# A change to a kernel

A Trainium2 kernel in raw Bass. Each change is traced through the code before it is run; then its result is given, and at the end why.

## The inputs

From the reference program:

~~~python
D_MODEL = 1024
BATCH = 1
SEQ = 256
DEPTH = 1
MLA_HEADS = 8
MLA_NOPE = 64
MLA_ROPE = 32
MLA_QK = MLA_NOPE + MLA_ROPE
MLA_V = 64
MLA_W = MLA_HEADS * MLA_V
MLA_Q_RANK = 256
MLA_KV_RANK = 128
ROPE_THETA = 10000.0
Q_BLOCK = 128
RWKV_HEADS = 8
RWKV_N = 64
RWKV_W = RWKV_HEADS * RWKV_N
DECAY_LORA = 64
AAA_LORA = 64
GATE_LORA = 128
MIX_W = MLA_W + RWKV_W
MLA_IN = MLA_Q_RANK + MLA_KV_RANK + MLA_ROPE
RWKV_IN = 3 * RWKV_W + DECAY_LORA + AAA_LORA + GATE_LORA
IN_W = MLA_IN + RWKV_IN
N_GROUPS = 4
EXPERTS_PER_GROUP = 8
N_EXPERTS = N_GROUPS * EXPERTS_PER_GROUP
TOP_K = 2
D_EXPERT = 256
NORM_EPS = 1e-6
LNX_EPS = 64e-5
DEPTH_2 = 2
D_PLE = 256
D_POOL = 512
D_CONV = D_MODEL - D_POOL
POOL_WINDOWS = (2, 4, 8, 16)
N_POOL_GROUPS = len(POOL_WINDOWS)
POOL_GROUP_DIM = D_POOL // N_POOL_GROUPS
CONV_WIDTH = 31
D_IN_PROJ = D_POOL + 2 * D_CONV
D_FF_DENSE = 2816
N_EXPERTS_2 = 8
D_FF_EXPERT = 3584
N_DENSE = (DEPTH_2 + 1) // 2
N_MOE = DEPTH_2 // 2
LN_EPS = 1e-5
def setup_inputs(seed=0):
    out = dict(first_inputs(seed))
    for name, value in second_inputs(seed + 1).items():
        if name != "x":
            out[name + "_2"] = value
    return out
def setup_inputs(seed=0):
    import zlib
    import numpy as np
    out = dict(_drawn_inputs(seed))
    spreads = {}
    factors = {'g_cq': 39.512,
     'rw_k_k': 44.671,
     'rw_k_a': 3.895,
     'rw_lnx_g': 7.944,
     'rw_lnx_b': 34.814,
     'b_group': 39.959,
     'b_expert': 22.173,
     'pool_scale_2': 5.848,
     'conv_b_2': 6.229,
     'conv_ln_g_2': 21.887,
     'conv_ln_b_2': 24.998,
     'g_kn': 16.512,
     'g_ckv': 3.293,
     'g_qn': 3.153,
     'g_mla_out': 6.902,
     'g_ffn': 4.526}
    for name, (base, spread) in spreads.items():
        noise = np.random.default_rng([zlib.crc32(name.encode()), seed]).standard_normal(out[name].shape)
        drawn = base * np.exp(spread * noise) if base else spread * noise
        out[name] = __import__('jax').numpy.asarray(drawn.astype(out[name].dtype))
    for name, factor in factors.items():
        out[name] = (out[name] * factor).astype(out[name].dtype)
    return out
~~~

## The kernel

This version passes the check below. Parts that the changes do not touch are left out, as marked.

~~~python
from contextlib import ExitStack
import numpy as np
import concourse.bass as bass
from concourse import mybir
F32 = mybir.dt.float32
I32 = mybir.dt.int32
U32 = mybir.dt.uint32
ALU = mybir.AluOpType
ACT = mybir.ActivationFunctionType
AX_X = mybir.AxisListType.X
RMAX = bass.bass_isa.ReduceOp.max
P = 128
D = 1024
S = 256
TT = S // P
KD = D // P
# ... lines 17 to 39 left out
NPC = D_POOL // P
# ... lines 41 to 43 left out
E2, F2 = 8, 3584
CAP2 = 128
SMALL = CAP2 // 2
# ... lines 47 to 55 left out
PLACE = 4096
PLACES = 7
HALFP = PLACE // 2
# ... lines 59 to 61 left out
        self.sem = sem
# ... lines 63 to 150 left out
def build(nc, x, positions, g_mix, w_in, g_cq, w_uq, g_ckv, w_uk, w_uv, g_qn, g_kn, g_mla_out, rw_mu, rw_w0, rw_w2,
# ... lines 152 to 155 left out
    with ExitStack() as ctx:
        def sb(name, shape, dtype=F32):
            return ctx.enter_context(nc.sbuf_tensor(name, shape, dtype))
        def sem(name):
            return ctx.enter_context(nc.semaphore(name))
        def steps(name):
            return Steps(sem(name), STEPS[name])
# ... lines 163 to 166 left out
        work = sb("work", [P, 14368])
# ... lines 168 to 170 left out
        before = sb("before", [P, P])
        iota = sb("iota", [P, P])
        iota_q = sb("iota_q", [P, P])
# ... lines 174 to 183 left out
        ps = ctx.enter_context(nc.psum_tensor("ps", [P, 8, 512], F32))
        def cut(base, at, *shape):
            n = int(np.prod(shape))
            v = base[:, at:at + n]
            names = "abcde"[:len(shape)]
            if len(shape) == 1:
                return v
            return v.rearrange(f"p ({' '.join(names)}) -> p {' '.join(names)}", **dict(zip(names[1:], shape[1:])))
        def spread(v, axis, n):
            v = v.unsqueeze(axis)
            return v.to_broadcast([*v.shape[:axis], n, *v.shape[axis + 1:]])
# ... lines 195 to 256 left out
        def tiny(*shape):
            at = at_small[0]
# ... lines 259 to 268 left out
        ld_x, ld_rows, ld_front, ld_gain = sem("ld_x"), sem("ld_rows"), sem("ld_front"), sem("ld_gain")
        ld_win = [sem(f"ld_win_{k}") for k in range(KD)]
        ld_uq, ld_woa, ld_wob = sem("ld_uq"), sem("ld_woa"), sem("ld_wob")
        out_written, gate_ready = sem("out_written"), sem("gate_ready")
        pool_step, act_step, dve_step = sem("pool_step"), sem("act_step"), sem("dve_step")
        consts = steps("consts")
        pe_f, act_f, dve_f = steps("pe_front"), steps("act_front"), steps("dve_front")
        ga_sel = cut(work, 0, TT, P)
        sc_sel = cut(work, 256, TT, P)
        sc_T = cut(work, 512, TT, P)
        xg = cut(work, 768, KD, P)
        hs = cut(work, 1792, 2, 512)
        hh = cut(work, 2816, 2, 512)
# ... lines 282 to 288 stand in the diff
        RT = 7480
        at_rt = [RT]
        def rt(*shape):
            at = at_rt[0]
            at_rt[0] += int(np.prod(shape))
            return cut(work, at, *shape)
        glog, elog, gtop, etop = rt(2, 8), rt(2, E1), rt(2, 8), rt(2, 8)
        gtop_i, etop_i = rt(2, 8), rt(2, 8)
        gsel, esel = rt(2), rt(2, 2)
        g_one, e_one = rt(2, NG), rt(2, 2, 8)
        in_group, spread_g = rt(2, 8), rt(2, NG, 8)
        diffs, w2 = rt(2, 5), rt(2, 2)
        gp = rt(2)
# ... lines 302 to 311 stand in the diff
        wg_sb = cut(rtr, 0, KD, NG)
        we_sb = cut(rtr, KD * NG, KD, E1)
        bg_sb = cut(rtr, KD * (NG + E1), NG)
        be_sb = cut(rtr, KD * (NG + E1) + NG, E1)
        w_router = cut(rtr, KD * (NG + E1) + NG + E1, KD, E2)
        up = cut(work, 0, NPC, 16 + S)
# ... lines 318 to 324 left out
        TILE, TAPS, WX = P // 4, CW // 4 + 1, S + CW - 3
# ... lines 326 to 341 left out
        ld_rtr, ld_conv, ld_pool, ld_lnp, ld_p = sem("ld_rtr"), sem("ld_conv"), sem("ld_pool"), sem("ld_lnp"), sem("ld_p")
        m1 = {k: steps(f"moe1_{k}") for k in ("pe", "act", "dve")}
        piece1 = [sem(f"piece1_{n}") for n in range(HALVES)]
        used1 = sem("used1")
        q_sel, q_gath, q_xg, q_scT, q_silu, q_hid, q_hT, q_hTs, q_yg, q_scat, q_add, q_turn = (
            sem("q_" + n) for n in ("sel", "gathered", "xg", "scT", "silu", "hidden", "hT", "hTs", "yg", "scattered", "added",
                                    "turned"))
        landed = [sem(f"landed_{n}") for n in range(PLACES)]
        used = sem("used")
        bl = {k: steps(f"block2_{k}") for k in ("pe", "act", "dve")}
        e_sel, e_gath, e_xg, e_scT, e_turn, e_silu, e_hid, e_hT, e_hTs, e_yg, e_scat, e_add = (
            sem("e_" + n) for n in ("sel", "gathered", "xg", "scT", "turned", "silu", "hidden", "hT", "hTs", "yg", "scattered", "added"))
        w_silu, w_hid, w_hT, w_hTs, n_silu, n_hid, n_hT, n_hTs, p_sel, p_gath, p_xg, p_scT, p_turn, p_yg, p_scat, p_add = (
            sem(n) for n in ("w_silu", "w_hidden", "w_hT", "w_hTs", "n_silu", "n_hidden", "n_hT", "n_hTs", "p_sel", "p_gathered",
                             "p_xg", "p_scT", "p_turned", "p_yg", "p_scattered", "p_added"))
        p_sel_w = sem("p_sel_w")
        more_done1, more_done2 = sem("more_done1"), sem("more_done2")
        q_sel_w, q_shift, e_sel_w, e_shift = sem("q_sel_w"), sem("q_shift"), sem("e_sel_w"), sem("e_shift")
        ld_gate_w, ld_ple_w = sem("ld_gate_w"), sem("ld_ple_w")
        ld_shift = [sem(f"ld_shift_{jj}") for jj in range(2)]
        EARLY = 2
        def feat_bank(i):
            return (4, 6, 2, 4, 5, 6, 7)[i]
        NQ = E1 // 4
        UNITS = F2 // 512
        UD = [512] * (FD // 512) + [FD % 512]
        def half_place(i):
            return (i + 2) % HALVES
        def place(n):
            at = (n + 1) % PLACES * PLACE
# ... lines 372 to 383 left out
        MIX = [("in", 1), ("in", 2), ("in", 0), ("pw", 0), ("out", 0), ("out", 1)]
# ... lines 385 to 390 left out
        MOE0 = MIX1 + len(MIX)
        PLE1 = MOE0 + E2 * len(MOE)
        def read(n):
            return used, n + 1
# ... lines 395 to 400 stand in the diff
                PAIR += [(m, what, u) for m in range(2) for what in ("w1", "w3")]
            if u > 0:
                PAIR += [(m, "w2", u - 1) for m in range(2)]
        assert len(PAIR) == 2 * len(MOE)
        def read_pair(m, what, u):
            return MOE0 + PAIR.index((m, what, u)) + 1
# ... lines 407 to 413 left out
        def _(sp):
# ... lines 415 to 426 left out
            def quad(q, first, it):
                for i in range(HALVES):
                    j = i % 4
                    at = half_place(i) * HALFP
# ... lines 431 to 456 left out
            def piece(n, src, slot_free=True):
                if n >= PLACES:
                    sp.wait_ge(used, n - PLACES + 1)
# ... lines 460 to 467 left out
                sp.dma_start(dst, src).then_inc(landed[(n + 1) % PLACES], 16)
# ... lines 469 to 507 left out
            def expert_piece(n, at, what, u):
# ... lines 509 to 516 left out
                sp.dma_start(dst, src).then_inc(landed[(n + 1) % PLACES], 16)
# ... lines 518 to 520 left out
            for i, (m, what, u) in enumerate(PAIR):
                n = MOE0 + i
                sp.wait_ge(used, n - PLACES + 1)
# ... lines 524 to 527 left out
            with sp.Fori(1, PAIRS) as p:
                both = [ranked(v[:, bass.ds(p, 1)]) for v in (wide_i, narrow_i)]
                for i, (m, what, u) in enumerate(PAIR):
                    n = MOE0 + i
                    sp.wait_ge(used, p * len(PAIR) + (n - PLACES + 1))
                    expert_piece(n, both[m], what, u)
            extra2 = sp.value_load(over_i[0:1, 0:1], min_val=0, max_val=S // CAP2 - 1)
            with sp.If(extra2 > 0):
                with sp.Fori(E2, 2 * E2) as e:
                    at = ranked(order_i[0:1, bass.ds(e - E2, 1)])
                    for i, (what, u) in enumerate(MOE):
                        n = MOE0 + i
                        sp.wait_ge(used, e * len(MOE) + (n - PLACES + 1))
# ... lines 541 to 543 left out
            for a in range(3):
                n = PLE1 + a
                sp.wait_ge(used, n - PLACES + 1)
# ... lines 547 to 554 left out
        def _(pool):
            count = [0]
            def link(ins):
                count[0] += 1
                ins.then_inc(pool_step, 1)
                pool.wait_ge(pool_step, count[0])
# ... lines 561 to 636 left out
        def _(act):
            count = [0]
            def link(ins):
                count[0] += 1
                ins.then_inc(act_step, 1)
                act.wait_ge(act_step, count[0])
# ... lines 643 to 790 left out
            def quad_act(it):
                act.wait_ge(q_turn, it + 1)
                act.activation(sc_T, ps[:, 3, 256:512].rearrange("p (t n) -> p t n", t=TT), ACT.Copy).then_inc(q_scT, 1)
                act.wait_ge(used1, it * HALVES + 8)
                act.activation(hs[:, 0, 0:F1], ps[:, 2, 0:F1], ACT.Silu).then_inc(q_silu, 1)
                act.wait_ge(used1, it * HALVES + 12)
                act.activation(yg.rearrange("p (b n) -> p b n", b=2), ps[:, 4:6, :], ACT.Copy).then_inc(q_yg, 1)
# ... lines 798 to 854 left out
            for u in range(len(UD)):
                for t in range(TT):
                    act.wait_ge(*(bp(f"up {u}") if t == 0 else read_dense("w3", u)))
                    if u > 0:
                        act.wait_ge(*bd(f"hidden {u - 1} {t}"))
                    ba.raise_by(act.activation(hs[:, t, 0:UD[u]], ps[:, t, 0:UD[u]], ACT.Silu), f"silu {u} {t}")
            tail_act(0)
            mixer_act(1)
            turned_x(1, "ffn 1")
            for t in range(TT):
# ... lines 865 to 891 stand in the diff
                    b = u % 2
                    act.wait_ge(used, it * len(MOE) + read_moe("w1", u))
                    if u >= 2:
                        act.wait_ge(e_hid, e * UNITS + (u - 1))
                    act.activation(hs[:, b, :], ps[:, b, :], ACT.Silu).then_inc(e_silu, 1)
                    if u == 2:
                        act.wait_ge(e_turn, e + 1)
# ... lines 899 to 907 stand in the diff
                    expert_act(e)
            tail_act(1)
        @block.tensor
        def _(pe):
# ... lines 912 to 954 left out
            for i in range(NF // 2):
                if i >= EARLY:
                    features(i)
                if i == 2:
                    pe.wait_ge(*dve_f("c normed"))
                    pe.wait_ge(*act_f("c 1"))
                    for t in range(TT):
                        for j in range(3):
                            at = (j % 2) * S + t * P
# ... lines 964 to 1081 left out
            for n in range(len(LVL)):
# ... lines 1083 to 1096 left out
                if n == 1:
                    pe.wait_ge(*act_f("akv 1"))
                    for c in range(NCH - 1):
                        half = slice(N * (c % 2), N * (c % 2) + N)
                        for h in range(2 * J):
                            par, j = h // J, h % J
                            at = ((c // 2) * J + j) * N
# ... lines 1104 to 1211 left out
            def quad_pe(it):
# ... lines 1213 to 1222 left out
                for n in range(2):
                    for j in range(4):
                        pe.wait_ge(piece1[half_place(4 * n + j)], (it + 1) * 16)
                    for k in range(KD):
                        for j in range(4):
                            at = half_place(4 * n + j) * HALFP
                            ins = mm(ps[32 * j:32 * j + 32, 2, n * F1:(n + 1) * F1], xg[:, k, 32 * j:32 * j + 32],
                                     ring[:, at + k * F1:at + (k + 1) * F1], start=(k == 0), stop=(k == KD - 1),
                                     tile_position=(0, 32 * j))
# ... lines 1232 to 1239 left out
                for n in range(2):
                    for c in range(2):
                        for j in range(4):
                            at = half_place(8 + j) * HALFP + c * D + n * 512
# ... lines 1244 to 1262 left out
            def has(n):
                pe.wait_ge(landed[(n + 1) % PLACES], 16 * (n // PLACES + 1))
            def mixer_pe(l, n0):
# ... lines 1266 to 1285 left out
                for i in range(NPC):
# ... lines 1287 to 1290 left out
                    else:
                        ins.then_inc(used, 2)
# ... lines 1293 to 1295 left out
                ins.then_inc(used, 1)
                pe.wait_ge(*ba(f"gate {l} {NPC - 1}"))
                for jj in range(2):
                    pe.wait_ge(ld_shift[jj], 16 * 16 * (l + 1))
                    for i in range(TAPS):
                        for g in range(4):
                            ins = mm(ps[TILE * g:TILE * (g + 1), 0, jj * S:(jj + 1) * S], tap_w[:, g, i, jj, :],
                                     by_tap[:, jj, g, 4 * i:4 * i + S], start=(i == 0), stop=(i == TAPS - 1),
                                     tile_position=(0, TILE * g))
# ... lines 1305 to 1332 left out
                pe.wait_ge(*ba(f"silu {l}"))
# ... lines 1334 to 1338 left out
                ins.then_inc(used, 1)
# ... lines 1340 to 1342 left out
                for t in range(TT):
# ... lines 1344 to 1346 left out
                    else:
                        ins.then_inc(used, 2)
            def ple_pe(l, n0, last):
# ... lines 1350 to 1368 left out
                else:
                    ins.then_inc(used, 1)
# ... lines 1371 to 1376 left out
                for t in range(TT):
# ... lines 1378 to 1385 left out
                    else:
                        ins.then_inc(used, 2)
# ... lines 1388 to 1390 left out
            def dense_down(u, t):
                n_c = UD[u] // P
# ... lines 1393 to 1395 left out
                pe.wait_ge(*bd(f"hT {u} {t}"))
# ... lines 1397 to 1401 left out
                if t == 1:
                    ins.then_inc(used, 1)
            def dense_turn(u, t):
                n_c = UD[u] // P
# ... lines 1406 to 1411 left out
            for u in range(len(UD)):
# ... lines 1413 to 1415 left out
                for t in range(TT):
                    if u > 0:
                        pe.wait_ge(*ba(f"silu {u - 1} {t}"))
# ... lines 1419 to 1421 left out
                    if t == 1:
                        ins.then_inc(used, 1)
# ... lines 1424 to 1430 left out
                    else:
                        ins.then_inc(used, 1)
# ... lines 1433 to 1444 left out
            def pair_gather(p, step):
                if step == 0:
                    pe.wait_ge(p_sel, 2 * p + 1)
                else:
# ... lines 1449 to 1492 stand in the diff
                    if m == 1:
# ... lines 1494 to 1541 stand in the diff
                        turn_hidden(0, u)
                        if not last:
                            pair_gather(p + 1, 0)
                    down(1, u - 1)
                    if u == 2:
                        pe.wait_ge(p_add, 4 * p + 5)
                        for m, of in enumerate((sc_sel, sc_n)):
                            for t in range(TT):
                                ins = turn_(ps[:, 7, m * S + t * P:m * S + (t + 1) * P], of[:, t, :], ident[:, :])
                        ins.then_inc(p_turn, 1)
                turn_hidden(1, UNITS - 1)
# ... lines 1553 to 1560 stand in the diff
                for k in range(KD):
                    for t in range(TT):
                        ins = mm(ps[:, 6 + k // 4, (k % 4) * P:(k % 4 + 1) * P], by_chunk(xn[:, t, :])[:, k, :], ga_sel[:, t, :],
                                 start=(t == 0), stop=(t == TT - 1))
# ... lines 1565 to 1574 left out
            def expert_pe(e):
                it, n9 = e + E2, e + 1
                pe.wait_ge(e_xg, n9)
                def has_piece(what, u):
                    n = MOE0 + MOE.index((what, u))
                    pe.wait_ge(landed[(n + 1) % PLACES], it * (16 * len(MOE) // PLACES) + 16 * (n // PLACES + 1))
                    return place(n)
                def rows_of(what, u, bank):
# ... lines 1583 to 1585 left out
                    ins.then_inc(used, 1)
                def turn_hidden(u):
                    pe.wait_ge(e_hid, e * UNITS + (u + 1))
# ... lines 1589 to 1591 left out
                def down(u):
                    w = has_piece("w2", u).rearrange("p (c n) -> p c n", c=4)
                    pe.wait_ge(e_hTs, e * UNITS + (u + 1))
# ... lines 1595 to 1598 left out
                    ins.then_inc(used, 1)
                for u in range(UNITS):
# ... lines 1601 to 1610 left out
                    if u == 2:
                        pe.wait_ge(e_add, 2 * n9)
                        for t in range(TT):
                            ins = turn_(ps[:, 6, t * P:(t + 1) * P], sc_sel[:, t, :], ident[:, :])
                        ins.then_inc(e_turn, 1)
# ... lines 1616 to 1628 stand in the diff
                with pe.Fori(0, E2) as e:
                    expert_pe(e)
                pe.wait_ge(e_xg, E2 + 1)
                for t in range(TT):
# ... lines 1633 to 1636 left out
        def _(dve):
            count = [0]
            tt, ts, stt, red, rec, cp = (dve.tensor_tensor, dve.tensor_scalar, dve.scalar_tensor_tensor, dve.tensor_reduce,
                                         dve.reciprocal, dve.tensor_copy)
            def link(ins):
                count[0] += 1
                ins.then_inc(dve_step, 1)
                dve.wait_ge(dve_step, count[0])
# ... lines 1645 to 1824 left out
            first, second = slice(0, N), slice(N, P)
# ... lines 1826 to 1849 left out
            def centre(t):
                y_h, mean_h, _ = heads_of(t)
# ... lines 1852 to 1854 left out
            def variance(t):
                _, _, var_h = heads_of(t)
# ... lines 1857 to 1859 left out
            def gated(t):
                y_h, _, var_h = heads_of(t)
# ... lines 1862 to 1956 left out
            def quad_dve(q, it, shifted=None):
# ... lines 1958 to 1962 left out
                dve.tensor_tensor(sel4, spread(iota_q[:, :].rearrange("p (j s) -> p j s", j=4), 1, TT),
                                  spread(slot[:, :, k4], 3, CAP1), ALU.is_equal).then_inc(q_sel_w, 1)
# ... lines 1965 to 1971 left out
                dve.tensor_tensor(hh[:, 0, 0:F1], hs[:, 0, 0:F1], ps[:, 2, F1:2 * F1], ALU.mult).then_inc(q_hid, 1)
                dve.wait_ge(q_hT, it + 1)
                dve.tensor_copy(hT[:, 0:2, :], ps[:, 3, 0:2 * P].rearrange("p (c s) -> p c s", c=2)).then_inc(q_hTs, 1)
# ... lines 1975 to 1981 left out
            with dve.If(extra > 0):
                with dve.Fori(1, extra + 1) as r:
                    dve.tensor_scalar(slot[:, :, :], slot[:, :, :], -float(CAP1), None, ALU.add).then_inc(q_shift, 1)
# ... lines 1985 to 2067 left out
            for u in range(len(UD)):
                for t in range(TT):
                    dve.wait_ge(*ba(f"silu {u} {t}"))
                    mark(bd, tt(hh[:, t, 0:UD[u]], hs[:, t, 0:UD[u]], ps[:, 2, 0:UD[u]], ALU.mult), f"hidden {u} {t}")
                    dve.wait_ge(*bp(f"hT {u} {t}"))
                    n_c = UD[u] // P
# ... lines 2074 to 2076 left out
                x_t = x_sb[:, t, :].rearrange("p (b n) -> p b n", b=2)
                ins = stt(x_t, x_t, ALPHA, ps[:, 4 + 2 * t:6 + 2 * t, :], ALU.mult, ALU.add)
                if t == 0:
                    link(ins)
            mark(bd, ins, "ffn 0")
# ... lines 2082 to 2092 stand in the diff
            top_two(bd, ba, in_group, 0)
            mark(bd, tt(mask[:, :, 0:E2], e_one[:, :, 0, :], e_one[:, :, 1, :], ALU.add), "mask")
            link(tt(e_one, e_one, spread(w2, 3, 8), ALU.mult))
            link(tt(comb[:, :, 0:E2], e_one[:, :, 0, :], e_one[:, :, 1, :], ALU.add))
            dve.wait_ge(*bp("places"))
            link(stt(slot_of[:, :, 0:E2], stage_ps(E2), 1.0, mask[:, :, 0:E2], ALU.add, ALU.mult))
            link(ts(slot[:, :, 0:E2], slot_of[:, :, 0:E2], -1.0, None, ALU.add))
            dve.memset(yg, 0.0).then_inc(p_yg, 1)
# ... lines 2101 to 2113 stand in the diff
            link(tt(outranks, spread(key, 1, E2), spread(key, 2, E2), ALU.is_gt))
            link(red(rank_e, outranks, AX_X, ALU.add))
            link(tt(one_of, spread(rank_e, 1, E2), spread(rank_of, 2, E2), ALU.is_equal))
            link(tt(weighed, one_of, spread(iota[:, 0:E2], 1, E2), ALU.mult))
            link(red(key, weighed, AX_X, ALU.add))
            link(cp(order_i[:, :], key))
            link(tt(weighed, one_of, spread(counts, 1, E2), ALU.mult))
            link(red(count_of, weighed, AX_X, ALU.add))
            link(tt(count_of, count_of, cap_of, ALU.is_gt))
            link(red(over, count_of, AX_X, ALU.max))
            mark(bd, cp(over_i[:, :], over), "over")
# ... lines 2125 to 2195 stand in the diff
                dve.tensor_tensor(ga_sel, spread(iota[:, :], 1, TT), slot_of[:, :, k].to_broadcast([P, TT, P]),
                                  ALU.is_equal).then_inc(e_sel_w, 1)
                dve.wait_ge(e_sel_w, n)
                dve.tensor_tensor(sc_sel, ga_sel, comb_of[:, :, k].to_broadcast([P, TT, P]), ALU.mult).then_inc(e_sel, 1)
            def take_x(n):
                dve.wait_ge(e_gath, n)
                dve.tensor_copy(xg[:, :, :].rearrange("p (b k) s -> p b (k s)", b=2), ps[:, 6:8, :]).then_inc(e_xg, 1)
# ... lines 2203 to 2206 left out
            def expert_dve(e):
                it, n9 = e + E2, e + 1
                k_next = bass.ds(dve.snap(e + 1), 1)
                for u in range(UNITS):
                    b = u % 2
                    dve.wait_ge(used, it * len(MOE) + read_moe("w3", u))
                    dve.wait_ge(e_silu, e * UNITS + (u + 1))
                    dve.tensor_tensor(hh[:, b, :], hs[:, b, :], ps[:, 2, :], ALU.mult).then_inc(e_hid, 1)
# ... lines 2215 to 2218 left out
                    dve.wait_ge(e_hT, e * UNITS + (u + 1))
                    dve.tensor_copy(hT[:, :, :].rearrange("p c s -> p (c s)"), ps[:, 3, :]).then_inc(e_hTs, 1)
# ... lines 2221 to 2226 left out
            with dve.If(extra2 > 0):
                dve.wait_ge(p_add, 4 * (PAIRS + 1) + 1)
                dve.tensor_tensor(slot_of[:, :, 0:E2], slot_of[:, :, 0:E2], spread(cap_of, 1, TT), ALU.subtract).then_inc(e_shift, 1)
# ... lines 2230 to 2239 left out
            dve.wait_ge(p_add, 4 * (PAIRS + 1) + 1)
# ... lines 2241 to 2261 left out
~~~

## The check

Each version is built for the chip and then run in the instruction-level simulator with its race detector on. The run must end, and the outputs must be finite and agree with the reference within bounds. A version can fail by a data race, a semaphore race, a deadlock, NaN or inf, wrong values, a read of memory that it has not written, or a refusal by the build. The simulator fills memory that was never written with NaN and refuses most reads of bytes that still belong to an earlier tile.

## Change 1, to the kernel above

~~~diff
--- before.py
+++ after.py
@@ -282,7 +282,7 @@
         hT = cut(work, 3840, 4, P)
         yg = cut(work, 4352, D)
         ga_n, sc_n, scT_n = (cut(work, at, TT, P) for at in (5376, 5632, 5888))
-        xg_n = cut(work, 6144, KD, SMALL)
+        xg_n = cut(work, 6144, KD * SMALL)
         hT_n = cut(work, 6656, 2, P)
         yg_n = cut(work, 6912, 512)
         hs_n, hh_n = cut(work, 2304, 256), cut(work, 3328, 256)
@@ -302,10 +302,11 @@
         comb8, mask8 = rt(2, 8), rt(2, 8)
         comb, mask, slot = rt(2, E1), rt(2, E1), rt(2, E1)
         over, over8 = rt(1), rt(8)
-        key, rank_e, rank_of, rev8, cap_of, up_of, count_of = (rt(E2) for _ in range(7))
+        key, rank_e, rank_of, rev8, cap_of, count_of = (rt(E2) for _ in range(6))
         outranks, one_of, weighed = rt(E2, E2), rt(E2, E2), rt(E2, E2)
         weighed2 = rt(2, E2, E2)
-        slot_of, slot_hi, comb_of = rt(2, E2 + 1), rt(2, E2 + 1), rt(2, E2 + 1)
+        slot_of, comb_of = rt(2, E2 + 1), rt(2, E2 + 1)
+        iota_h = rt(2, SMALL)
         over_i = sb("over_i", [P, 1], I32)
         order_i = sb("order_i", [P, E2], I32)
         rtr = sb("rtr", [P, KD * (NG + E1) + NG + E1 + KD * E2])
@@ -395,6 +396,8 @@
         def read_moe(what, u):
             return MOE0 + MOE.index((what, u)) + 1
         PAIRS = E2 // 2
+        WIDTHS = ((CAP2, SMALL), (CAP2, SMALL // 2), (CAP2, SMALL), (SMALL, SMALL))
+        NARROW_RANKS = (6, 7, 5, 4)
         PAIR = []
         for u in range(UNITS + 1):
             if u < UNITS:
@@ -865,27 +868,29 @@
                 ba.raise_by(act.activation(xn[:, t, :], x_sb[:, t, :], ACT.Copy), f"x kept {t}")
             act.wait_ge(*bd("diffs"))
             ba.raise_by(act.activation(diffs, diffs, ACT.Exp), "exp")
-            def pair_act(p, width):
+            def pair_act(p):
+                widths = WIDTHS[p]
+                f_of = [512 * w // P for w in widths]
                 for u in range(UNITS):
                     for m, (silu, hid) in enumerate(((w_silu, w_hid), (n_silu, n_hid))):
-                        up = "w1" if m == 0 and width == 512 else "w3"
-                        act.wait_ge(used, p * len(PAIR) + read_pair(m, up, u))
+                        act.wait_ge(used, p * len(PAIR) + read_pair(m, "w1" if widths[m] == P else "w3", u))
                         if u > 0:
                             act.wait_ge(hid, p * UNITS + u)
-                        f = width if m == 0 else 256
-                        act.activation(hs[:, 0, 0:f] if m == 0 else hs_n, ps[:, 2 * m, 0:f], ACT.Silu).then_inc(silu, 1)
+                        f = f_of[m]
+                        act.activation(hs[:, 0, 0:f] if m == 0 else hs_n[:, 0:f], ps[:, 2 * m, 0:f], ACT.Silu).then_inc(silu, 1)
                     if u == 2:
                         act.wait_ge(p_turn, p + 1)
                         for m, to in enumerate((sc_T, scT_n)):
                             act.activation(to, ps[:, 7, m * S:(m + 1) * S].rearrange("p (t n) -> p t n", t=TT),
                                            ACT.Copy).then_inc(p_scT, 1)
                 act.wait_ge(used, p * len(PAIR) + read_pair(0, "w2", UNITS - 1))
-                if width == 512:
+                if widths[0] == P:
                     act.activation(yg.rearrange("p (b n) -> p b n", b=2), ps[:, 4:6, :], ACT.Copy).then_inc(p_yg, 1)
                 else:
                     act.activation(yg[:, 0:512], ps[:, 4, :], ACT.Copy).then_inc(p_yg, 1)
                 act.wait_ge(used, p * len(PAIR) + read_pair(1, "w2", UNITS - 1))
-                act.activation(yg_n, ps[:, 6, :], ACT.Copy).then_inc(p_yg, 1)
+                y = D * widths[1] // P
+                act.activation(yg_n[:, 0:y], ps[:, 6, 0:y], ACT.Copy).then_inc(p_yg, 1)
             def expert_act(e):
                 it = e + E2
                 for u in range(UNITS):
@@ -899,9 +904,8 @@
                         act.activation(sc_T, ps[:, 6, 0:2 * P].rearrange("p (t n) -> p t n", t=TT), ACT.Copy).then_inc(e_scT, 1)
                 act.wait_ge(used, it * len(MOE) + read_moe("w2", UNITS - 1))
                 act.activation(yg.rearrange("p (b n) -> p b n", b=2), ps[:, 4:6, :], ACT.Copy).then_inc(e_yg, 1)
-            with act.Fori(0, PAIRS - 1) as p:
-                pair_act(p, 512)
-            pair_act(PAIRS - 1, 256)
+            for p in range(PAIRS):
+                pair_act(p)
             extra2 = act.value_load(over_i[0:1, 0:1], min_val=0, max_val=S // CAP2 - 1)
             with act.If(extra2 > 0):
                 with act.Fori(0, E2) as e:
@@ -1449,44 +1453,52 @@
                     if step == 2:
                         pe.wait_ge(p_sel, 2 * p + 2)
                     pe.wait_ge(p_xg, 3 * p + step)
-                n, of, ks = (SMALL, ga_n, range(KD)) if step == 2 else (P, ga_sel, range(4 * step, 4 * step + 4))
+                n, of, ks = (WIDTHS[p][1], ga_n, range(KD)) if step == 2 else (P, ga_sel, range(4 * step, 4 * step + 4))
                 for i, k in enumerate(ks):
                     for t in range(TT):
                         ins = mm(ps[:, 7, i * n:(i + 1) * n], by_chunk(xn[:, t, :])[:, k, :], of[:, t, 0:n],
                                  start=(t == 0), stop=(t == TT - 1))
                 ins.then_inc(p_gath, 1)
-            def pair_scatter(p, step, wide):
+            def pair_scatter(p, step):
                 if step == 0:
                     pe.wait_ge(p_scT, 2 * p + 2)
                     pe.wait_ge(p_yg, 2 * p + 2)
                 else:
                     pe.wait_ge(p_add, 4 * p + (step + 1))
                 t, n = step // 2, step % 2
-                half = slice(SMALL * n, SMALL * (n + 1))
-                if wide:
+                widths = WIDTHS[max(p - 1, 0)]
+                if widths[0] == P:
                     mm(ps[:, 7, :], sc_T[:, t, :], yg[:, n * 512:(n + 1) * 512], start=True, stop=False)
                 else:
+                    half = slice(SMALL * n, SMALL * (n + 1))
                     mm(ps[:, 7, :], sc_T[half, t, :], yg[half, 0:512], start=True, stop=False)
-                mm(ps[:, 7, :], scT_n[half, t, :], yg_n[half, :], start=False, stop=True).then_inc(p_scat, 1)
-            def pair_pe(p, wide, last):
+                w, parts = widths[1], SMALL // widths[1]
+                for j in range(parts):
+                    at = slice(w * (parts * n + j), w * (parts * n + j + 1))
+                    y = 512 // parts
+                    ins = mm(ps[:, 7, j * y:(j + 1) * y], scT_n[at, t, :], yg_n[at, 0:y], start=False, stop=(j == parts - 1))
+                ins.then_inc(p_scat, 1)
+            def pair_pe(p):
+                widths, last = WIDTHS[p], p == PAIRS - 1
                 hid, hTs, hT_done = (w_hid, n_hid), (w_hTs, n_hTs), (w_hT, n_hT)
-                pe.wait_ge(p_xg, 3 * p + 3)
+                pe.wait_ge(p_xg, 3 * p + 2)
                 def has_piece(m, what, u):
-                    n = MOE0 + PAIR.index((m, what, u))
-                    pe.wait_ge(landed[(n + 1) % PLACES], p * (16 * len(PAIR) // PLACES) + 16 * (n // PLACES + 1))
+                    n = MOE0 + p * len(PAIR) + PAIR.index((m, what, u))
+                    has(n)
                     return place(n)
                 def rows_of(m, what, u):
                     w = chunked(has_piece(m, what, u), 512)
-                    up_side = what == "w3"
+                    n = widths[m]
+                    parts, up_side = P // n, what == "w3"
+                    f = 512 // parts
                     for k in range(KD):
-                        if m == 0 and wide:
+                        if parts == 1:
                             ins = mm(ps[:, int(up_side), :], xg[:, k, :], w[:, k, :], start=(k == 0), stop=(k == KD - 1))
                             continue
-                        for j in range(2):
-                            half = slice(SMALL * j, SMALL * (j + 1))
-                            of = xg[:, k, half] if m == 0 else xg_n[:, k, :]
-                            ins = mm(ps[half, 2 * m, 256 * up_side:256 * up_side + 256], of, w[:, k, 256 * j:256 * j + 256],
-                                     start=(k == 0), stop=(k == KD - 1), tile_position=(0, SMALL * j))
+                        for j in range(parts):
+                            of = xg[:, k, n * j:n * (j + 1)] if m == 0 else cut(xg_n, 0, KD, n)[:, k, :]
+                            ins = mm(ps[n * j:n * (j + 1), 2 * m, 256 * up_side:256 * up_side + f], of, w[:, k, f * j:f * (j + 1)],
+                                     start=(k == 0), stop=(k == KD - 1), tile_position=(0, n * j))
                     ins.then_inc(used, 1)
                 def turn_hidden(m, u):
                     pe.wait_ge(hid[m], p * UNITS + (u + 1))
@@ -1494,48 +1506,52 @@
                         pe.wait_ge(w_hTs, p * UNITS + (u + 1))
                     elif u == UNITS - 1:
                         pe.wait_ge(n_hTs, p * UNITS + u)
-                    n_c = 4 if m == 0 and wide else 2
-                    of = hh[:, 0, 0:n_c * P] if m == 0 else hh_n
-                    for c in range(n_c):
+                    of = hh[:, 0, :] if m == 0 else hh_n
+                    for c in range(4 * widths[m] // P):
                         ins = turn_(ps[:, 3, c * P:(c + 1) * P], of[:, c * P:(c + 1) * P], ident[:, :])
                     ins.then_inc(hT_done[m], 1)
                 def down(m, u):
                     w = has_piece(m, "w2", u).rearrange("p (c n) -> p c n", c=4)
                     pe.wait_ge(hTs[m], p * UNITS + (u + 1))
                     first, final = u == 0, u == UNITS - 1
-                    if m == 0 and wide:
-                        for n in range(2):
+                    n, of = widths[m], hT if m == 0 else hT_n
+                    parts = P // n
+                    per = 4 // parts
+                    if parts == 1:
+                        for b in range(2):
                             for c in range(4):
-                                ins = mm(ps[:, 4 + n, :], hT[:, c, :], w[:, c, n * 512:(n + 1) * 512], start=(first and c == 0),
+                                ins = mm(ps[:, 4 + b, :], hT[:, c, :], w[:, c, b * 512:(b + 1) * 512], start=(first and c == 0),
                                          stop=(final and c == 3))
                     else:
-                        of = hT if m == 0 else hT_n
+                        y = D // parts
                         for c in range(4):
-                            for n in range(2):
-                                half = slice(SMALL * n, SMALL * (n + 1))
-                                ins = mm(ps[half, 4 + 2 * m, :], of[:, c % 2, SMALL * (c // 2):SMALL * (c // 2 + 1)],
-                                         w[:, c, n * 512:(n + 1) * 512], start=(first and c == 0), stop=(final and c == 3),
-                                         tile_position=(0, SMALL * n))
+                            for j in range(parts):
+                                ins = mm(ps[n * j:n * (j + 1), 4 + 2 * m, 0:y], of[:, c % per, n * (c // per):n * (c // per + 1)],
+                                         w[:, c, j * y:(j + 1) * y], start=(first and c == 0), stop=(final and c == 3),
+                                         tile_position=(0, n * j))
                     ins.then_inc(used, 1)
                 for u in range(UNITS):
                     if u > 0:
-                        pe.wait_ge(*((w_silu if wide else w_hid), p * UNITS + u))
+                        pe.wait_ge(*((w_silu if widths[0] == P else w_hid), p * UNITS + u))
                     rows_of(0, "w1", u)
                     if u == 0:
-                        pair_scatter(p, 0, True)
+                        pair_gather(p, 2)
                     else:
+                        if u == 1:
+                            pair_scatter(p, 3)
                         turn_hidden(0, u - 1)
                     rows_of(0, "w3", u)
                     if u == 0:
-                        pair_scatter(p, 1, True)
+                        pe.wait_ge(p_xg, 3 * p + 3)
+                        pair_scatter(p, 0)
                     else:
                         turn_hidden(1, u - 1)
                     rows_of(1, "w1", u)
                     if u == 0:
-                        pair_scatter(p, 2, True)
+                        pair_scatter(p, 1)
                     rows_of(1, "w3", u)
                     if u == 0:
-                        pair_scatter(p, 3, True)
+                        pair_scatter(p, 2)
                         continue
                     down(0, u - 1)
                     if u == UNITS - 1:
@@ -1553,8 +1569,6 @@
                 if not last:
                     pair_gather(p + 1, 1)
                 down(0, UNITS - 1)
-                if not last:
-                    pair_gather(p + 1, 2)
                 down(1, UNITS - 1)
             def gather(n):
                 pe.wait_ge(e_sel, n)
@@ -1616,13 +1630,12 @@
                 gather(n9 + 1)
                 turn_hidden(UNITS - 1)
                 down(UNITS - 1)
-            for step in range(3):
+            for step in range(2):
                 pair_gather(0, step)
-            with pe.Fori(0, PAIRS - 1) as p:
-                pair_pe(p, True, False)
-            pair_pe(PAIRS - 1, False, True)
+            for p in range(PAIRS):
+                pair_pe(p)
             for step in range(4):
-                pair_scatter(PAIRS, step, False)
+                pair_scatter(PAIRS, step)
             extra2 = pe.value_load(over_i[0:1, 0:1], min_val=0, max_val=S // CAP2 - 1)
             with pe.If(extra2 > 0):
                 gather(1)
@@ -2082,11 +2095,12 @@
             tail_dve(0)
             mixer_dve(1)
             link(ts(rev8, iota[:, 0:E2], -1.0, float(E2 - 1), ALU.mult, ALU.add))
-            link(cp(rank_of[:, 0:PAIRS], iota[:, 0:PAIRS]))
-            link(ts(rank_of[:, PAIRS:], iota[:, PAIRS:E2], -1.0, float(E2 - 1 + PAIRS), ALU.mult, ALU.add))
-            link(dve.memset(cap_of, float(SMALL)))
-            link(dve.memset(cap_of[:, 0:PAIRS - 1], float(CAP2)))
-            link(ts(up_of, cap_of, -1.0, float(CAP2), ALU.mult, ALU.add))
+            for m in range(2):
+                link(cp(iota_h[:, m, :], iota[:, 0:SMALL]))
+                for p in range(PAIRS):
+                    at = slice(m * PAIRS + p, m * PAIRS + p + 1)
+                    link(dve.memset(rank_of[:, at], float(NARROW_RANKS[p] if m else p)))
+                    link(dve.memset(cap_of[:, at], float(WIDTHS[p][m])))
             dve.wait_ge(*bp("logits"))
             link(cp(in_group, ps[:, 4:6, 8:8 + E2]))
             link(dve.memset(diffs[:, :, 0:4], 0.0))
@@ -2101,13 +2115,14 @@
             dve.memset(yg_n, 0.0).then_inc(p_yg, 1)
             dve.memset(sc_T, 0.0).then_inc(p_scT, 1)
             dve.memset(scT_n, 0.0).then_inc(p_scT, 1)
-            def pair_select(of, lo, hi, weight, to, count_w):
-                for half, slots_of in ((slice(0, SMALL), lo), (slice(SMALL, P), hi)):
-                    dve.tensor_tensor(of[:, :, half], spread(iota[:, half], 1, TT), slots_of.to_broadcast([P, TT, SMALL]),
-                                      ALU.is_equal).then_inc(p_sel_w, 1)
-                dve.wait_ge(p_sel_w, count_w)
-                dve.tensor_tensor(to, of, weight.to_broadcast([P, TT, P]), ALU.mult).then_inc(p_sel, 1)
-            pair_select(ga_sel, slot[:, :, 0:1], slot[:, :, 0:1], comb[:, :, 0:1], sc_sel, 2)
+            def pair_select(m, p, slots_of, weights):
+                width = WIDTHS[p][m]
+                names = iota[:, :] if width == P else iota_h.rearrange("p a n -> p (a n)") if width == SMALL else iota_q[:, :]
+                of, to = (ga_sel, ga_n)[m], (sc_sel, sc_n)[m]
+                dve.tensor_tensor(of, spread(names, 1, TT), slots_of.to_broadcast([P, TT, P]), ALU.is_equal).then_inc(p_sel_w, 1)
+                dve.wait_ge(p_sel_w, 2 * p + m + 1)
+                dve.tensor_tensor(to, of, weights.to_broadcast([P, TT, P]), ALU.mult).then_inc(p_sel, 1)
+            pair_select(0, 0, slot[:, :, 0:1], comb[:, :, 0:1])
             counts = ps[:, 6, 2 * E2:3 * E2]
             link(stt(key, counts, float(E2), rev8, ALU.mult, ALU.add))
             link(dve.memset(key[:, 0:1], 1.0e6))
@@ -2125,71 +2140,67 @@
             def by_rank(to, of):
                 link(tt(weighed2, spread(of, 2, E2), spread(one_of, 1, TT), ALU.mult))
                 link(red(to, weighed2, AX_X, ALU.add))
-            by_rank(slot_of[:, :, 0:E2], slot[:, :, 0:E2])
-            by_rank(comb_of[:, :, 0:E2], comb[:, :, 0:E2])
-            link(tt(slot_hi[:, :, 0:E2], slot_of[:, :, 0:E2], spread(up_of, 1, TT), ALU.add))
-            for v, empty in ((slot_of, -1.0), (slot_hi, -1.0), (comb_of, 0.0)):
-                link(dve.memset(v[:, :, E2:E2 + 1], empty))
             def take(p, step):
                 dve.wait_ge(p_gath, 3 * p + (step + 1))
-                to = (xg[:, 0:4, :], xg[:, 4:8, :], xg_n)[step]
-                dve.tensor_copy(to.rearrange("p k s -> p (k s)"), ps[:, 7, :]).then_inc(p_xg, 1)
+                n = 512 if step < 2 else KD * WIDTHS[p][1]
+                to = xg[:, 4 * step:4 * step + 4, :].rearrange("p k s -> p (k s)") if step < 2 else xg_n[:, 0:n]
+                dve.tensor_copy(to, ps[:, 7, 0:n]).then_inc(p_xg, 1)
             def pair_add(p, step):
                 dve.wait_ge(p_scat, 4 * p + (step + 1))
                 dve.wait_ge(p_add, 4 * p + (step + 1))
                 t, n = step // 2, step % 2
                 x_t = x_sb[:, t, n * 512:(n + 1) * 512]
                 dve.tensor_tensor(x_t, x_t, ps[:, 7, :], ALU.add).then_inc(p_add, 1)
-            def product(p, m, u, width):
+            def product(p, m, u):
                 dve.wait_ge(used, p * len(PAIR) + read_pair(m, "w3", u))
                 dve.wait_ge((w_silu, n_silu)[m], p * UNITS + (u + 1))
-                if m == 0 and width == 512:
-                    dve.tensor_tensor(hh[:, 0, :], hs[:, 0, :], ps[:, 1, :], ALU.mult).then_inc(w_hid, 1)
-                elif m == 0:
-                    dve.tensor_tensor(hh[:, 0, 0:256], hs[:, 0, 0:256], ps[:, 0, 256:512], ALU.mult).then_inc(w_hid, 1)
-                else:
-                    dve.tensor_tensor(hh_n, hs_n, ps[:, 2, 256:512], ALU.mult).then_inc(n_hid, 1)
-            def turned_copy(p, m, u, width):
+                f = 512 * WIDTHS[p][m] // P
+                to, of = (hh[:, 0, 0:f], hs[:, 0, 0:f]) if m == 0 else (hh_n[:, 0:f], hs_n[:, 0:f])
+                up_of = ps[:, 1, :] if f == 512 else ps[:, 2 * m, 256:256 + f]
+                dve.tensor_tensor(to, of, up_of, ALU.mult).then_inc((w_hid, n_hid)[m], 1)
+            def turned_copy(p, m, u):
                 dve.wait_ge((w_hT, n_hT)[m], p * UNITS + (u + 1))
+                f = 512 * WIDTHS[p][m] // P
                 to = (hT if m == 0 else hT_n).rearrange("p c s -> p (c s)")
-                f = width if m == 0 else 256
                 dve.tensor_copy(to[:, 0:f], ps[:, 3, 0:f]).then_inc((w_hTs, n_hTs)[m], 1)
-            def pair_dve(p, width, last):
-                if not last:
-                    wide_next, narrow_next = bass.ds(dve.snap(p + 1), 1), bass.ds(dve.snap(p + PAIRS + 1), 1)
+            def pair_dve(p):
+                last = p == PAIRS - 1
                 for u in range(UNITS):
                     if u == 0:
-                        pair_add(p, 0)
+                        take(p, 2)
                     else:
-                        turned_copy(p, 0, u - 1, width)
-                    product(p, 0, u, width)
+                        if u == 1:
+                            pair_add(p, 3)
+                        turned_copy(p, 0, u - 1)
+                    product(p, 0, u)
                     if u == 0:
-                        for step in range(1, 4):
+                        for step in range(3):
                             pair_add(p, step)
                     else:
-                        turned_copy(p, 1, u - 1, width)
-                    product(p, 1, u, width)
+                        turned_copy(p, 1, u - 1)
+                    product(p, 1, u)
                     if u == 3 and not last:
                         dve.wait_ge(p_turn, p + 1)
-                        pair_select(ga_sel, slot_of[:, :, wide_next], slot_hi[:, :, wide_next], comb_of[:, :, wide_next], sc_sel,
-                                    4 * p + 6)
-                        pair_select(ga_n, slot_of[:, :, narrow_next], slot_hi[:, :, narrow_next], comb_of[:, :, narrow_next], sc_n,
-                                    4 * p + 8)
-                turned_copy(p, 0, UNITS - 1, width)
+                        for m in range(2):
+                            at = slice(p + 1 + m * PAIRS, p + 2 + m * PAIRS)
+                            pair_select(m, p + 1, slot_of[:, :, at], comb_of[:, :, at])
+                turned_copy(p, 0, UNITS - 1)
                 if not last:
                     take(p + 1, 0)
-                turned_copy(p, 1, UNITS - 1, width)
+                turned_copy(p, 1, UNITS - 1)
                 if not last:
                     take(p + 1, 1)
-                    take(p + 1, 2)
-            pair_select(ga_n, *(v[:, :, PAIRS:PAIRS + 1] for v in (slot_of, slot_hi, comb_of)), sc_n, 4)
-            for step in range(3):
-                take(0, step)
+            take(0, 0)
+            by_rank(slot_of[:, :, 0:E2], slot[:, :, 0:E2])
+            by_rank(comb_of[:, :, 0:E2], comb[:, :, 0:E2])
+            for v, empty in ((slot_of, -1.0), (comb_of, 0.0)):
+                link(dve.memset(v[:, :, E2:E2 + 1], empty))
+            pair_select(1, 0, slot_of[:, :, PAIRS:PAIRS + 1], comb_of[:, :, PAIRS:PAIRS + 1])
+            take(0, 1)
             dve.wait_ge(*ba("x kept 1"))
             ts(x_sb[:, :, :], x_sb[:, :, :], ALPHA, None, ALU.mult).then_inc(p_add, 1)
-            with dve.Fori(0, PAIRS - 1) as p:
-                pair_dve(p, 512, False)
-            pair_dve(PAIRS - 1, 256, True)
+            for p in range(PAIRS):
+                pair_dve(p)
             for step in range(4):
                 pair_add(PAIRS, step)
             def select(k, n):
~~~

### Trace

1. The hunks, in order.
- `xg_n` becomes flat, 512 columns.
- The `rt` region drops `up_of` (8) and `slot_hi` (18) and gains `iota_h` (128).
- `WIDTHS` and `NARROW_RANKS` are new. Pair 1's narrow expert gets 32 slots.
- `pair_act` is unrolled over pairs, with widths taken per pair.
- On PE, `pair_gather`, `pair_scatter` and `pair_pe` take widths from the table. Gather step 2 moves into u=0 of its own pair, and scatter 3 moves into u=1. Bank 7 and `p_xg`, `p_gath`, `p_scat`, `p_add` are touched.
- On DVE, `rank_of`, `cap_of` and `iota_h` are built by memsets and copies. `pair_select` is one compare instead of two. `take`, `product`, `pair_add` are reordered to match PE.

2. Space. Summing `rt` with E1=32, NG=4: 519 up to `over8`, then 48, 192, 128, 36, 128, giving 1051. From 7480 that ends at 8531, against 14368 columns of `work`. The old end was 8429. Whether another block-2 buffer starts between is in left-out lines; the verdict does not rest on it.

3. Semaphore `p_sel_w`. `pair_select(0,0)` raises it to 1 and waits `2 * p + m + 1` = 1. (1,0) gives 2, (0,1) gives 3 and waits 3, (1,3) gives 8 and waits 8. `p_sel` follows the same count, and `pair_gather` waits 2p+1 and 2p+2. Consistent.

4. Selection values. Is `iota_q` the right name list for 32 slots? `quad_dve` compares it, viewed as four groups, with slots shifted by CAP1 per round, so each group holds 0 to 31. `ga_n[:, t, 32j+s]` is therefore the same for every j. `iota_h` is two copies of `iota[:, 0:64]`, written through `link` before use. An unselected token has slot -1 and matches nothing.

5. Narrow arithmetic at n=32. The gather puts 8*32=256 columns in bank 7; `take` copies `KD * WIDTHS[p][1]` = 256; `cut(xg_n, 0, KD, n)` reads that layout. `rows_of` writes partitions 32j of bank 2, columns 0:128 for w1 and 256:384 for w3, from weight columns 128j. `start` clears a bank by quadrant, and the w1 sums are complete before w3 starts, so no partial sum is lost.
The product uses 128 columns. One transpose gives `hT_n[:, 0, 32j+s]`. In `down`, per=1, so chunk c reads columns 32c, which is feature block c. Output is bank 6, columns 0:256, for weight columns 256j. ACT copies 256 columns to `yg_n`. All agree. At n=64, per=2 and chunk c uses `c % 2`, column 64*(c//2); also right.

6. Scatter at p=2, from pair 1 (128, 32). parts=2. For n=0 the rows are 0:32 and 32:64, into columns 0:256 and 256:512, holding model columns 0:512. For n=1 the rows are 64:96 and 96:128. The first matmul has `start=True` over all 512 columns, so both parts add. Values are right, and only the written 256 columns of `yg_n` are read.

7. Are those two parts safe side by side? They are K=32 matmuls in different row tiles, writing different columns of bank 7 on all quadrants, with no wait between. The Trainium skill's PSUM page states that different row tiles must not access one bank at the same time, and that such writes raise a collision on silicon. The kernel above paired row tiles by the same `half`, so this pairing is new. Both sit on one PE queue, and the TensorE page says matmuls start and complete in program order, though row tiles overlap in time. This is a hazard on the chip; whether the simulator reports it between two instructions of one queue is not shown by the printed lines. Start partition 96 for a row tile is among the positions that page lists, so the operand is legal there.

8. Gather step 2 moved. PE initially runs gathers 0 and 1, then pair p starts after `p_xg` 3p+2. At u=0: w1 rows, gather 2 (waits `p_sel` 2p+2 and `p_xg` 3p+2), w3 rows, wait `p_xg` 3p+3, scatter 0. DVE at u=0: take 2 (waits `p_gath` 3p+3), product, adds 0 to 2. Bank 7 is thus read by take 1 before gather 2, and by take 2 before scatter 0. No cycle: take 2 needs only gather 2, and the product needs the w3 rows, issued before PE waits on anything later.

9. Scatter and add order. Scatter 1 waits `p_add` 4p+2, scatter 2 waits 4p+3, scatter 3 waits 4p+4 at u=1. DVE does adds 0 to 2, then product(1,0), then add 3, then the turned copy. product(1,0) needs the narrow w3 rows, which PE issues before scatter 2, and `n_silu`. PE's turns at u=2 wait `p_add` 4p+5, that is, after add 3. With p=0 the ALPHA scaling gives 1. At p=4 the total is 1+16+4=21, matching `4 * (PAIRS + 1) + 1`.

10. Reuse of buffers. `ga_n` is rewritten at u=3 after `p_turn` and after take(p,2) saw gather 2 finished. `xg_n` is rewritten by take(p+1,2), behind gather(p+1,2), which follows pair p's last narrow rows on PE. `sc_T` is rewritten after `p_turn`, later on PE than scatter 3. `yg` and `yg_n` are rewritten after the final `used` counts, later than scatter 3 too.

11. Bank 0 for pair 3 (64, 64). ACT waits for "w3", since gate and up share the bank; PE waits `w_hid` before the next w1. The first write, at u=0, follows `turn_hidden` of pair 2, which waited on its products. Pair 0's start now waits `p_xg` 2 instead of 3; DVE's earlier reads of banks 4 to 6 stand before take(0,1).

12. Pieces. `n = MOE0 + p * len(PAIR) + ...` with len 42, divisible by 7, gives the old slot and the old wait, raised by 96 per pair. SP's Fori counts agree. The position-to-rank map puts ranks 6, 7, 5, 4 at positions 4 to 7, with `cap_of` alongside; `order_i` uses the same positions.

13. Overflow. Rank 7 of 512 assignments holds at most 64, so beyond 32 at most 32 remain; rank 3 holds at most 128, beyond 64 at most 64. The extra pass takes 128, and subtracts the same `cap_of`. Start of DVE: take(0,0) needs only gather(0,0), which needs `p_sel` 1, so no cycle with the later `by_rank`.

14. Weighing. Counts, layouts and orderings close. The one open fault is possible, not certain: the K=32 row tiles in bank 7 at p=2. Under in-order PE accounting it would not show, and the values would be right. Riskiest new access otherwise: scatter 0 overwriting bank 7 after gather 2, closed by `pe.wait_ge(p_xg, 3 * p + 3)`. The forecast is a pass, with a bank conflict as the main rival.

Verdict before the run: it passes the check (chance of passing: 64 in 100).

### Result

The version failed with a data race.

~~~text
PsumBankConflict: PSUM bank conflict (core 0): PE WRITE(ps) and the earlier PE WRITE(ps) both use PSUM bank 7, partitions 0-31, and nothing orders them: the earlier instruction is PE instruction #4442 and engine PE is only synchronized with PE instructions through #4432. PSUM collision: two Tensor Engine matmuls from different row tiles (stationary operands at SBUF partitions 0 and 32, tiling mode 32x128) write the same PSUM bank quadrant (partitions 0-127 and 0-127) without ordering. The PE array runs different row tiles of one tiling mode concurrently; on trn2 this is NRT error 1004 (PSUM_COLLISION) at 4 or more fp32 columns per matmul and silently wrong sums at 1-2 columns.
Prior Instruction I-6346 :  PE Matmult out=[dt.float32@ps_set+3584:[[4096, 128], [1, 256]]] in=[dt.float32@work_set+6912:[[14368, 32], [1, 256]], dt.float32@work_set+5888:[[14368, 32], [1, 128]]] start_tensor_calc=False stop_tensor_calc=False tile_size=(32, 128) tile_position=(0, 0) 
Current Instruction I-6347 :  PE Matmult out=[dt.float32@ps_set+3840:[[4096, 128], [1, 256]]] in=[dt.float32@work_set+466688:[[14368, 32], [1, 256]], dt.float32@work_set+465664:[[14368, 32], [1, 128]]] start_tensor_calc=False stop_tensor_calc=True tile_size=(32, 128) tile_position=(32, 0)  update:S[p_scattered]++1
~~~

## Trying a fix

Step 7 found this: I-6346 and I-6347 are the two narrow parts, stationary rows 0 and 32 of `scT_n`, writing bank 7 columns 0 and 256. A repair can complete each part before the next; a counted PE wait keeps the 32-slot layout.

~~~diff
--- before.py
+++ after.py
@@ -357,4 +357,5 @@
                              "p_xg", "p_scT", "p_turned", "p_yg", "p_scattered", "p_added"))
         p_sel_w = sem("p_sel_w")
+        p_part = sem("p_part")
         more_done1, more_done2 = sem("more_done1"), sem("more_done2")
         q_sel_w, q_shift, e_sel_w, e_shift = sem("q_sel_w"), sem("q_shift"), sem("e_sel_w"), sem("e_shift")
@@ -1460,4 +1461,5 @@
                                  start=(t == 0), stop=(t == TT - 1))
                 ins.then_inc(p_gath, 1)
+            parts_done = [0]
             def pair_scatter(p, step):
                 if step == 0:
@@ -1478,4 +1480,8 @@
                     y = 512 // parts
                     ins = mm(ps[:, 7, j * y:(j + 1) * y], scT_n[at, t, :], yg_n[at, 0:y], start=False, stop=(j == parts - 1))
+                    if j < parts - 1:
+                        parts_done[0] += 1
+                        ins.then_inc(p_part, 1)
+                        pe.wait_ge(p_part, parts_done[0])
                 ins.then_inc(p_scat, 1)
             def pair_pe(p):
~~~

Only the four scatters at p=2 have two parts, so `p_part` rises to 4, each increment followed by its own wait before the row tile at 32 or 96 starts. Rows 64 and later scatters already stand behind `p_add`. The wait depends only on an issued matmul, so it adds no cycle. What remains is one more semaphore and faults that the early stop hid; the orderings around pairs 2 and 3 recount cleanly. Chance of passing: 86 in 100.

The patched version passed the check.

The run confirms that a completed first part before the second satisfies the check; the patched version was not run on a chip. The wait cures the fault, with no more order than the shared bank needs. It gives up the overlap of the two row tiles, and PE queues nothing past the first part until it completes. The three hunks passed together, and the printed lines show no other such place.

## Why change 1 failed

The deciding rule is in the Trainium skill's PSUM page: different row tiles of one tiling mode may not write one bank's quadrant at the same time, and software must order them; disjoint columns do not help. A chip would be harmed: the page measures error 1004 at four or more columns, and these write 256. The kernel before the change issued one narrow matmul per step, and the next `half` waited on `p_add`.

The trace in hindsight. Step 7 found the pair, the bank and the skill's rule, then discounted them: "whether the simulator reports it between two instructions of one queue is not shown". Step 14 ranked the fault "possible, not certain". The assumption was that in-order PE issue might count as ordering. The page that step 7 cited already rules that out for the chip, since it reports the collision between two TensorE writes. The `for j in range(parts)` loop of the failing version has no wait, so the pair occurs at p=2 on every schedule, at each of the four steps. The patched version puts the wait there.

The column-tile matmuls of step 5 differ: their stationary rows span all 128 partitions and their outputs lie on disjoint partitions, which that page allows.

The run of the patched version showed no second fault. These counts recheck: 1051 columns in step 2, 21 for `p_add` in step 9, 96 per pair in step 12. Step 13's bounds are too low, because `dve.memset(key[:, 0:1], 1.0e6)` forces expert 0 to rank 0 whatever its count. The other seven experts may then share all 512 assignments, so rank 7 can hold 73 and rank 3 can hold 170. The remainders, 41 and 106, still fit the extra pass of 128, so the step's conclusion stands.

To carry over. When a change makes matmuls whose stationary operands lie in different row tiles, for example by splitting a contraction into pieces, check that no two of them in one tiling mode write the same PSUM bank and quadrant without a synchronisation that completes the first, even in disjoint columns and on one PE queue.
